# A change to a kernel

A Trainium2 kernel in raw Bass. Each change is traced through the code before it is run; then its result is given, and at the end why.

## The inputs

From the reference program:

~~~python
D_MODEL = 2048
BATCH = 1
SEQ = 256
DEPTH = 1
SSM_WIDTH = D_MODEL // 2
SSM_GROUP = 16
SSM_GROUPS = SSM_WIDTH // SSM_GROUP
SSM_STATE = 64
DT_MIN = 0.001
DT_MAX = 0.1
ATTN_HEADS = 8
HEAD_DIM = 128
ATTN_WIDTH = ATTN_HEADS * HEAD_DIM
MOBA_BLOCK = 256
MOBA_TOPK = 3
Q_BLOCK = 128
REL_BUCKETS = 32
REL_MAX_DIST = 128
D_FF = 4 * D_MODEL
N_MOD = 6
EPS = 1e-6
NEG_INF = -1e30
IN_WIDTH = SSM_WIDTH + 3 * ATTN_WIDTH + 2 * D_MODEL
D_RNN = 2048
N_RNN_BLOCKS = 8
RNN_BLOCK = D_RNN // N_RNN_BLOCKS
CONV_WIDTH = 4
LRU_C = 8.0
N_Q_HEADS = 32
N_KV_HEADS = 4
HEAD_DIM_2 = 64
Q_GROUP = N_Q_HEADS // N_KV_HEADS
WINDOW = 128
ATTN_BLOCK = 128
ROPE_THETA = 10000.0
D_FF_2 = 4 * D_MODEL
RMS_EPS = 1e-6
NEG_INF_2 = -1e30
IN_SPLITS = (D_RNN, D_RNN, N_Q_HEADS * HEAD_DIM_2, N_KV_HEADS * HEAD_DIM_2, N_KV_HEADS * HEAD_DIM_2, D_MODEL, D_MODEL)
IN_OFFSETS = tuple(int(o) for o in np.cumsum(IN_SPLITS)[:-1])
D_IN = int(sum(IN_SPLITS))
_drawn_inputs = setup_inputs
def setup_inputs(seed=0):
    out = dict(first_inputs(seed))
    for name, value in second_inputs(seed + 1).items():
        if name != "x":
            out[name + "_2"] = value
    return out
def setup_inputs(seed=0):
    import zlib
    import numpy as np
    out = dict(_drawn_inputs(seed))
    spreads = {}
    factors = {'rel_bias': 2.681,
     'norm_mix_g': 8.0,
     'ssm_a_re': 64.0,
     'ssm_a_im': 64.0,
     'ssm_log_dt': 64.0,
     'ssm_b_re': 64.0,
     'ssm_b_im': 64.0,
     'ssm_c_re': 64.0,
     'ssm_c_im': 64.0,
     'b_glu': 35.349,
     'norm_mlp_g': 5.078,
     'b_rg_a_2': 61.472,
     'b_rg_x_2': 8.0,
     'attn_sinks_2': 4.004,
     'conv_b_2': 3.519}
    for name, (base, spread) in spreads.items():
        noise = np.random.default_rng([zlib.crc32(name.encode()), seed]).standard_normal(out[name].shape)
        drawn = base * np.exp(spread * noise) if base else spread * noise
        out[name] = __import__('jax').numpy.asarray(drawn.astype(out[name].dtype))
    for name, factor in factors.items():
        out[name] = (out[name] * factor).astype(out[name].dtype)
    return out
~~~

## The kernel

This version passes the check below. Parts that the changes do not touch are left out, as marked.

~~~python
from contextlib import ExitStack
import math
import numpy as np
import concourse.bass as bass
from concourse import mybir
from concourse.alu_op_type import AluOpType as ALU
F32 = mybir.dt.float32
F32R = mybir.dt.float32r
I32 = mybir.dt.int32
ACT = mybir.ActivationFunctionType
AX = mybir.AxisListType.X
P = 128
T = 256
D = 2048
NEG = -1e30
RAWN = 4
# ... lines 17 to 45 left out
def constants():
    ident = np.eye(P, dtype=np.float32)
# ... lines 48 to 56 left out
    part = np.zeros((P, 4), np.float32)
    part[:, 0] = np.tile(inv.astype(np.float32), 4)
# ... lines 59 to 82 left out
    def at(self, name):
        return self.sem, self.value[name]
class Operand:
    def __init__(self, R, *blocks):
        self.R, self.blocks = R, blocks
    def hi(self, k, n=1):
        o = self.blocks[k // 8] * 4096 + (k % 8) * T
        return self.R[:, o:o + n * T]
    def lo(self, k, n=1):
        o = self.blocks[k // 8] * 4096 + 2048 + (k % 8) * T
        return self.R[:, o:o + n * T]
# ... lines 94 to 124 left out
def program(nc, ctx, I, out, scr_x, scr_b):
# ... lines 126 to 135 left out
    R = sb("R", [P, 16384], F32R)
    F = sb("F", [P, 24576])
    ident = sb("ident", [P, P])
# ... lines 139 to 142 left out
    part = sb("part", [P, 4])
# ... lines 144 to 147 left out
    PS = ctx.enter_context(nc.psum_tensor("PS", [P, 8, 512], F32))
    def fv(off, n):
        return F[:, off:off + n]
    def f3(off, k, n=T):
        return F[:, off:off + k * n].rearrange("p (k n) -> p k n", k=k)
    w2 = lambda n: I[n].rearrange("o a b -> (o a) b")
    rows = lambda n: I[n].rearrange("o (k p) -> (o k) p", p=P)
    XT, GA, GB, U, E0, STG, BB, SW, XN, LB, CT = 0, 0, 4096, 8192, 10240, 12288, 14336, 14336, 17408, 17408, 19456
    Q, K, V, BH, AW, GLT, XR, FFR = 10240, 12288, 14336, 16384, 18432, 20880, 10240, 0
    XC, Q2, KK, VN, ROT, VT, GW, AWK2, GT, O = 0, 4096, 14336, 15360, 16384, 18432, 17408, 20480, 14336, 4096
    S0, S1, S2, S3 = (fv(STG + 128 * i, 128) for i in range(4))
    ldt = fv(STG + 512, 2)
    relb, hot, negr = fv(STG + 516, 8), fv(STG + 524, 384), fv(STG + 908, 384)
    xn = f3(XN, 2, D)
# ... lines 162 to 168 stand in the diff
    C_C, C_G1, C_BADA = 0, 16, 32
    C_GM, C_GF, C_SD, C_BG = 128, 144, 160, 168
    C_PRE, C_POST, C_MPRE, C_MPOST, C_LAM = 176, 192, 208, 224, 240
# ... lines 172 to 219 left out
    h, h_b, yg, ys, ya, mg, h2, hid = (Operand(R, *b) for b in ((0, 1), (1,), (2,), (0,), (3,), (1, 2), (0, 3), (1, 2)))
# ... lines 221 to 229 left out
    vt, at, gt_ = Tally(), Tally(), Tally()
    v_once = Points(sem("v_once"), "ones", "eps", "eps2", "cact", "ldt", "mag_arg", "angle", "turn", "turn2", "f", "f2",
                    "bias", "gfp", "rstd1", "ct2", "ga0", "ga1", "ga2", "A2", "rstd2", "angle2", "rope", "lam", "spc", "ss2", "rstd3", "r1", "y", "rstd4",
                    "rs4", "ms", "msr", "rstdf")
    a_once = Points(sem("a_once"), "th", "cols", "dt", "mag", "sin", "std1", "b", "part0", "part1", "part2", "part3", "part4", "std2", "sin2", "lam", "std3", "std3b",
# ... lines 235 to 241 left out
    evac_a = {n: sem("a_" + n) for n in ("ga", "gb", "q", "k", "v", "hid", "gr", "gt", "wo")}
    evac_v = {n: sem("v_" + n) for n in ("u", "ps", "pa", "res1", "ff", "part", "res2", "hid", "conv", "rp", "ap", "o")}
    e_done = sem("e_done")
    bu_done, rot_done, scan_done, z_used, post_done, y_done = (sem(n) for n in (
        "bu_done", "rot_done", "scan_done", "z_used", "post_done", "y_done"))
    gelu_v, gelu_a, yg_ready = sem("gelu_v"), sem("gelu_a"), sem("yg_ready")
    bh_done, bh_copied, v_turned, v_copied = sem("bh_done"), sem("bh_copied"), sem("v_turned"), sem("v_copied")
    sc_done, max_done, exp_done, prob_done, pt_done, pt_copied, av_done, ya_hi, ya_ready = (sem(n) for n in (
        "sc_done", "max_done", "exp_done", "prob_done", "pt_done", "pt_copied", "av_done", "ya_hi", "ya_ready"))
    glu_t, glu_v, glu_hi, ys_ready = sem("glu_t"), sem("glu_v"), sem("glu_hi"), sem("ys_ready")
    mg_sum, mg_turned, mg_hi, mg_ready = sem("mg_sum"), sem("mg_turned"), sem("mg_hi"), sem("mg_ready")
# ... lines 253 to 269 left out
    def panel(name, i, W, k0, nkt, c0, operand, ready, freed, by_token=False):
        v = W.rearrange("(k p) n -> p k n", p=P)
        x = Panel(name, i, len(unit_src), nkt // 2, 2, operand, ready, freed, by_token)
        for u in range(nkt // 2):
            unit_src.append(v[:, k0 + 2 * u:k0 + 2 * u + 2, c0:c0 + 512])
            panel_of.append(x)
        panels.append(x)
        return x
    def rg_panel(name, p, W, freed):
        v = W.rearrange("o b (k p) j -> p (o b k) j", p=P)
        x = Panel(name, p, len(unit_src), 1, 4, xc, lambda k: (xc_ready, k // 4 + 1), freed)
        unit_src.append(v[:, 4 * p:4 * p + 4, :])
        panel_of.append(x)
        panels.append(x)
# ... lines 284 to 306 stand in the diff
        for ch in range(4):
            for i in range(4):
                j = c0 + 4 * ch + i
                panel("ff1", j, W1, 0, 16, ch * 2048 + i * 512, src, ready, (evac_v["hid"], j + 1))
            for i in range(4):
                panel(name2, 4 * ch + i, W2, ch * 16, 16, i * 512, hidden,
                      lambda k, j=c0 + 4 * ch: (hid_ready, j + k // 4 + 1), freed2(4 * ch + i), name2 == "o" or ch < 3)
    ffn(w2("w_ff1"), w2("w_ff2"), h2, lambda k: (h2_ready, k + 1), hid, 0, "ff2",
        lambda i: (evac_v["ff"], i + 1) if i < 12 else (evac_v["res2"], i - 11))
    for i in range(4):
        panel("conv", i, w_in2, 0, 16, i * 512, H if i > 1 else HU,
# ... lines 318 to 344 left out
    end_of = {(x.name, x.i): x.last for x in panels}
# ... lines 346 to 350 left out
        elif x.name in ("o", "conv") or x.name == "ff2" and x.i < 12:
# ... lines 352 to 354 left out
    def passed(name, i):
        return unit_done, end_of[name, i] + 1
# ... lines 357 to 389 left out
    at_unit = {u[1]: j for j, u in enumerate(units) if u[0] == "w"}
# ... lines 391 to 395 left out
    def prepared(n):
        if n < 0:
            return [at_ada[n + NADA]] + [at_unit[i] for i in EARLY.get(n + NADA, ())]
        if n < len(TAKEN):
            return []
        first = max(NSTART, at_unit[min(n - 1 + LOOK, NW - 1)] + 1)
        return range(first, at_unit[min(n + LOOK, NW - 1)] + 1)
# ... lines 403 to 407 left out
    rstd1 = PS[:, 4, T:2 * T]
    def norm_tile(k):
        return PS[:, ((2, 3, 5) if k < 8 else (5, 6, 7))[k % 8 % 3], 0:T]
# ... lines 411 to 417 stand in the diff
        t = time_of(j)
        places = [*range(RAWN), *(t[2] if t else ())]
        return places[j % len(places)]
    users = [[j for j in range(len(units)) if slot(j) == i] for i in range(STAGES)]
    nth = {j: n for u in users for n, j in enumerate(u)}
    def words(j):
        i = slot(j)
        return raw[:, i, :] if i < RAWN else time_of(j)[2][i]
# ... lines 426 to 451 left out
    def tensor_program():
        free = {b: (h_ready, 8) if b in (2, 3) else None for b in range(8)}
        def wait_bank(b):
            if free[b] is not None:
                pe.wait_ge(*free[b])
        def condition():
            pe.wait_ge(c_in, 32)
            pe.transpose(PS[:, 6, 0:16], S0[0:16, :], ident[0:16, 0:16]).then_inc(p_once.sem, 1)
# ... lines 460 to 465 left out
        def bias():
            pe.wait_ge(hot_in, 64)
            pe.wait_ge(*a_once.at("cols"))
# ... lines 469 to 485 left out
        def stats(point, src, made, read, bank=4):
# ... lines 487 to 598 left out
        def ssm():
            pe.wait_ge(m_copied, 8)
            for i in range(18):
                r = i - 2
                if r >= 0:
# ... lines 604 to 623 left out
                    t.then_inc(y_done, 1)
                    free[yb] = (yg_ready, ft + 1)
                if i < 16:
# ... lines 627 to 638 left out
                    free[4] = free[5] = (scan_done, i + 1)
                for p in range(4):
                    yield from ssm_pause(4 * i + p)
        def bias_tiles():
            pe.wait_ge(bias_in, 16 * 9)
            for i in range(4):
                wait_bank(4 + i % 2)
# ... lines 646 to 651 stand in the diff
            yield
            pe.wait_ge(mg_sum, n0 + i + 1)
            for b in range(2):
                bank = 4 + 2 * (i % 2) + b
                wait_bank(bank)
                for m in (2 * b, 2 * b + 1):
                    for j in range(2):
                        o = (m % 2) * T + j * P
                        t = pe.transpose(PS[:, bank, o:o + P], g[:, j, m * P:m * P + P], ident[:, :])
                free[bank] = (mg_ready, n0 + i + 1)
            t.then_inc(mg_turned, 1)
            yield
        def head(hd):
            w, ba = awv[:, hd % 3, :], 4 + hd % 3
            pt = w[:, 384:768]
            pe.wait_ge(evac_a["k"], hd // 4 + 1)
            wait_bank(ba)
            pe.matmul(PS[:, ba, 0:256], q3[:, hd, 128:256], k3[:, hd, :], start=True, stop=True)
            pe.matmul(PS[:, ba, 256:384], q3[:, hd, 0:128], k3[:, hd, 0:128], start=True, stop=True).then_inc(sc_done, 1)
            for i in range(5):
                yield
            pe.wait_ge(prob_done, hd + 1)
            for src, dst in ((256, 0), (0, 128), (128, 256)):
                t = pe.transpose(PS[:, ba, dst:dst + P], w[:, src:src + P], ident[:, :])
            t.then_inc(pt_done, 1)
            yield
# ... lines 678 to 684 stand in the diff
            free[ba] = (ya_ready, hd + 1)
            yield
        def stats3():
            yield
            pe.wait_ge(*v_once.at("ss2"))
            stats("stat3", ss2, v_once.at("ss2"), a_once.at("std3"))
            stats("stat3b", ss[:, :], (n_sum, SQ_WO), a_once.at("std3b"), 5)
        def swap_halves(i, n, dst):
# ... lines 693 to 699 left out
            free[4] = free[5] = (q_v, 3 * i + 1)
            yield
        def turn_v2():
            pe.wait_ge(q_a, 6)
            wait_bank(6)
            for m in range(2):
# ... lines 706 to 712 stand in the diff
            ba = (4 + 2 * r, 5 + 2 * r)
            w = aw2[:, r, :]
            s_, pt = w[:, 0:768], w[:, 768:1536]
            qt = Q2 + pr * T
            pe.wait_ge(q_v, 16)
            hs = [slice(64 * x, 64 * x + 64) for x in range(2)]
            for x in range(2):
                wait_bank(ba[x])
            for x in range(2):
                pe.matmul(PS[:, ba[x], 0:256], F[hs[x], qt + 128:qt + 256], F[hs[x], KK + kv * T:KK + kv * T + T], start=True, stop=True)
            for x in range(2):
                t = pe.matmul(PS[:, ba[x], 256:384], F[hs[x], qt:qt + 128], F[hs[x], KK + kv * T:KK + kv * T + 128], start=True, stop=True)
            t.then_inc(s2_done, 1)
            for i in range(4):
                yield
            pe.wait_ge(p2_done, pr + 1)
            for x in range(2):
                o = x * 384
                for src, dst in ((256, 0), (0, 128), (128, 256)):
                    t = pe.transpose(PS[:, ba[x], dst:dst + P], s_[:, o + src:o + src + P], ident[:, :])
            t.then_inc(t2_done, 1)
# ... lines 734 to 740 stand in the diff
                t = pe.matmul(PS[hs[x], ba[0], 128:256], fv(VN + 256 + kv * 64, 64), pt[:, 384 * x + 256:384 * x + 384], start=False, stop=True,
                              skip_group_check=True)
            t.then_inc(o2_done, 1)
            free[ba[0]] = free[ba[1]] = (o2_copied, pr + 1)
            yield
        def stats4b():
# ... lines 747 to 751 left out
            free[4] = v_once.at("rs4")
# ... lines 753 to 835 left out
        def unit_by_token(x, u, s):
            for kk in range(2):
# ... lines 838 to 840 left out
                for i in range(2):
                    o, first, end = PS[:, x.bank + i, :], k == 0, k == 2 * x.units - 1
                    hi, lo = (a[:, i * P:i * P + P] for a in (x.operand.hi(k), x.operand.lo(k)))
# ... lines 844 to 847 left out
        def side(n):
# ... lines 849 to 859 left out
            if n == NORM1[0]:
                free[5] = h_ready, 8
# ... lines 862 to 867 left out
            for g, t in enumerate(close_tick):
                if n == t:
                    new.append(acc_close(g, close_bank[g]))
            if n in ROW_CLOSE:
# ... lines 872 to 877 stand in the diff
                stats_by_tile("stat2", SQ_RES1 + 3, 0, a_once.at("std2"))
            if n == end_of["ff1", 15] + 3:
                new.append(turn_f())
            if n == end_of["ff2", 15] + 5:
                new.append(stats3())
            for i in range(4):
                if n == end_of["Q", i] + 1:
                    new.append(swap_halves(i, 4, fv(Q2 + 1024 * i, 1024)))
            if n == end_of["KV", 0]:
                new += [swap_halves(4, 2, fv(VT + 512, 512)), turn_v2()]
            new += [pair(pr) for pr in range(16) if n == PAIR_TICK[pr]]
            if n == end_of["wo2", 3]:
                stats_by_tile("stat4", SQ_WO + 3, 4, a_once.at("std4"))
            if n == end_of["ff1", 19] + 2:
                new.append(stats4b())
            if n == end_of["ff1", 19] + 6:
# ... lines 894 to 896 left out
    HEAD_TICK = [end_of["v", 0] + 2] * 3 + [end_of["v", 0] + 10] + [end_of["v", 1] + 2] * 3 + [end_of["v", 1] + 11]
    PAIR_TICK = [end_of["KV", 0] + 1 + 4 * (pr % 2) + 8 * (pr // 2) for pr in range(16)]
    SOFTPLUS_TICK = end_of["ff1", 4]
    def merges(n):
        x = ends.get(n)
# ... lines 902 to 908 stand in the diff
        def setup():
            for k in range(4):
                t = v.memset(xh_[k], 0.0)
# ... lines 912 to 916 left out
            v.wait_ge(*a_once.at("th"))
# ... lines 918 to 924 left out
        def angles():
            v.wait_ge(*a_once.at("dt"))
# ... lines 927 to 929 left out
            v.wait_ge(*a_once.at("sin"))
# ... lines 931 to 949 left out
        def inverse(std):
            v.wait_ge(*a_once.at(std))
            v.reciprocal(rstd[:, :], rstd[:, :]).then_inc(v_once.sem, 1)
        def parameters():
# ... lines 954 to 958 left out
            v.wait_ge(*a_once.at("mag"))
# ... lines 960 to 987 left out
            v.tensor_tensor(d_, d_, g_, ALU.subtract).then_inc(v_own, 1)
# ... lines 989 to 998 left out
            v.tensor_tensor(fr2, mag2, fr2, ALU.subtract).then_inc(v_own, 1)
# ... lines 1000 to 1011 left out
        def softplus():
# ... lines 1013 to 1018 left out
            v.wait_ge(*a_once.at("lam"))
# ... lines 1020 to 1064 left out
        def matrices_c():
# ... lines 1066 to 1079 left out
            c0, c1 = (by_t(fv(CT + 1024 * ci, 1024)) for ci in range(2))
            n0, n1 = (by_t(x) for x in ct2_)
# ... lines 1082 to 1120 left out
        def factor1():
            v.wait_ge(*a_once.at("std1"))
# ... lines 1123 to 1132 left out
        def ssm():
            for i in range(16):
# ... lines 1135 to 1152 left out
                v.tensor_tensor(bu[:, :, 1, :], bu[:, :, 1, :], z[:, :, 1, :], ALU.subtract).then_inc(v_own, 1)
# ... lines 1154 to 1162 left out
        def gelu(ft):
            yb = 6 + ft % 2
            x, g = ss[:, :], PS[:, yb, T:2 * T]
            v.wait_ge(y_done, 2 * ft + 2)
# ... lines 1167 to 1182 left out
            v.scalar_tensor_tensor(yg.lo(ft), g, 0.5, yg.hi(ft).bitcast(F32), ALU.mult, ALU.subtract).then_inc(yg_ready, 1)
        def head(hd):
# ... lines 1185 to 1187 left out
            v.wait_ge(sc_done, hd + 1)
            v.wait_ge(bh_copied, 4)
            if hd > 2:
                v.wait_ge(av_done, hd - 2)
            v.scalar_tensor_tensor(s_[:, 0:256], PS[:, ba, 0:256], SCALE1, bh[:, hd, :], ALU.mult, ALU.add).then_inc(v_own, 1)
            first = vt.one()
            v.scalar_tensor_tensor(s_[:, 256:384], PS[:, ba, 256:384], SCALE1, bh[:, hd, 128:256], ALU.mult, ALU.add).then_inc(v_own, 1)
# ... lines 1195 to 1201 left out
            v.wait_ge(exp_done, hd + 1)
# ... lines 1203 to 1208 left out
            v.wait_ge(ya_hi, hd + 1)
            v.tensor_tensor(ya.lo(hd), PS[:, ba, 0:256], ya.hi(hd).bitcast(F32), ALU.subtract).then_inc(ya_ready, 1)
        def glu(p, x):
# ... lines 1212 to 1214 left out
            for half in range(2):
# ... lines 1216 to 1219 left out
                v.tensor_tensor(t_, yg.hi(k, 2).bitcast(F32), yg.lo(k, 2).bitcast(F32), ALU.add).then_inc(v_own, 1)
# ... lines 1221 to 1223 left out
            v.scalar_tensor_tensor(ys.lo(4 * p, 4), full, 0.5, ys.hi(4 * p, 4).bitcast(F32), ALU.mult, ALU.subtract).then_inc(ys_ready, 1)
# ... lines 1225 to 1227 left out
        def both_halves(x):
            i = x.i
            v.wait_ge(*passed(x.name, i))
            if x.name == "u":
                if i == 0:
                    v.wait_ge(acc_turned, 2)
                v.wait_ge(*a_once.at("part%d" % i))
                v.tensor_tensor(fv(U + 1024 * i, 1024), banks(x), half_sum(i), ALU.add).then_inc(evac_v["u"], 1)
            else:
# ... lines 1237 to 1239 left out
                v.wait_ge(*a_once.at("part%d" % (2 + i)))
                v.tensor_tensor(fv(GA + 1024 * i, 1024), banks(x), half_sum(2 + i), ALU.add).then_inc(v_once.sem, 1)
            yield
        def gate1(x, off, done):
            g = fv(off + 1024 * x.i, 1024)
            v.wait_ge(*passed(x.name, x.i))
            if x.name == "ps":
                v.wait_ge(evac_a["ga"], x.i + 1)
            v.scalar_tensor_tensor(g, g, 1.0, banks(x), ALU.add, ALU.mult).then_inc(done, 1)
            yield
        def gate2(x, off, off1, done, made, op, n0):
            g = fv(off + 1024 * x.i, 1024)
            v.wait_ge(*passed(x.name, x.i))
            v.wait_ge(evac_a["gb" if x.name == "pa" else "gt"], x.i + 1)
            v.wait_ge(made, 4)
# ... lines 1255 to 1264 stand in the diff
            if done is evac_v["res1"]:
                v.wait_ge(x2_in[p], 16)
                v.wait_ge(*modacc_at(2, 1))
            else:
                v.wait_ge(evac_v["part"], p + 1)
# ... lines 1270 to 1280 left out
        def add_squares(p, n0):
            sq = sqt.rearrange("p (k n) -> p n k", k=4)
            v.wait_ge(n_sq, n0 + p + 1)
            if p == 0:
                v.tensor_reduce(ss[:, :], sq, AX, ALU.add).then_inc(n_sum, 1)
            else:
                v.tensor_reduce(sumt, sq, AX, ALU.add).then_inc(v_own, 1)
                v.wait_ge(v_own, vt.one())
                v.wait_ge(n_sum, n0 + p)
                v.tensor_tensor(ss[:, :], ss[:, :], sumt, ALU.add).then_inc(n_sum, 1)
        def added_f(x):
            p = x.i % 4
            full, o = PS[:, x.bank:x.bank + 2, :], Of[:, :, p * 512:p * 512 + 512]
            v.wait_ge(*passed("ff2", x.i))
# ... lines 1295 to 1300 left out
        def residual_part():
            v.wait_ge(*modacc_at(5, 1))
            v.wait_ge(evac_v["res1"], 4)
            for q in range(4):
# ... lines 1305 to 1309 left out
                t.then_inc(evac_v["part"], 1)
                yield
                yield
        def norm2():
# ... lines 1314 to 1317 left out
            for n in range(10):
# ... lines 1319 to 1323 left out
                if n > 1:
                    for q in (2 * n - 4, 2 * n - 3):
                        v.wait_ge(n_hi, q + 1)
                        v.scalar_tensor_tensor(h2.lo(q), strip(q), mod[:, 48 + q:49 + q], h2.hi(q).bitcast(F32),
                                               ALU.add, ALU.subtract).then_inc(h2_ready, 1)
# ... lines 1329 to 1332 left out
        def hidden(x, op):
            j = x.i
            r = ffr[:, j % 2, :]
            v.wait_ge(evac_a["hid"], j + 1)
# ... lines 1337 to 1343 left out
            v.tensor_tensor(op.lo(k, 4), r, op.hi(k, 4).bitcast(F32), ALU.subtract).then_inc(hid_ready, 1)
        def rope_tables():
# ... lines 1346 to 1354 left out
            v.wait_ge(*a_once.at("sin2"))
# ... lines 1356 to 1360 left out
        def before_norm3(p):
            yield
            yield
            for m in range(4):
                k = 4 * p + m
                v.wait_ge(hu_hi, k + 1)
                v.scalar_tensor_tensor(HU.lo(k), xr3[:, k, :], gfp[:, k:k + 1], HU.hi(k).bitcast(F32), ALU.mult, ALU.subtract).then_inc(hu_ready, 1)
# ... lines 1368 to 1511 left out
        def pair(pr):
            r, kv = pr % 2, pr // 4
            ba = (4 + 2 * r, 5 + 2 * r)
            w = aw2[:, r, :]
            s_ = w[:, 0:768]
            mx, es_, sm = w[:, 1536:1540], w[:, 1540:1544], w[:, 1544:1548]
            yield
            v.wait_ge(s2_done, pr + 1)
            v.wait_ge(rope_in, 64)
            if pr > 1:
                v.wait_ge(o2_done, pr - 1)
            for x in range(2):
                o = x * 384
                v.scalar_tensor_tensor(s_[:, o:o + 256], PS[:, ba[x], 0:256], 0.125, msk, ALU.mult, ALU.add)
                t = v.scalar_tensor_tensor(s_[:, o + 256:o + 384], PS[:, ba[x], 256:384], 0.125, msk[:, 128:256], ALU.mult, ALU.add)
            t.then_inc(v_own, 1)
            v.wait_ge(v_own, vt.one())
            for x in range(2):
                o = x * 384
                v.tensor_reduce(mx[:, 2 * x:2 * x + 1], s_[:, o:o + 256], AX, ALU.max)
                t = v.tensor_reduce(mx[:, 2 * x + 1:2 * x + 2], s_[:, o + 256:o + 384], AX, ALU.max)
            t.then_inc(v_own, 1)
            v.wait_ge(v_own, vt.one())
            skb = sink[:, 2 * pr:2 * pr + 2].unsqueeze(2).broadcast_to([P, 2, 2])
            two = lambda a: a.rearrange("p (a b) -> p a b", a=2)
            v.tensor_tensor(two(mx), two(mx), skb, ALU.max).then_inc(v_own, 1)
            v.wait_ge(v_own, vt.one())
            v.tensor_tensor(two(es_), skb, two(mx), ALU.subtract)
            v.tensor_scalar(mx, mx, -1.0, None, ALU.mult).then_inc(m2_done, 1)
            yield
            yield
            v.wait_ge(x2_done, pr + 1)
            v.tensor_tensor(sm, sm, es_, ALU.add).then_inc(v_own, 1)
            v.wait_ge(v_own, vt.one())
            v.reciprocal(sm, sm).then_inc(v_own, 1)
            v.wait_ge(v_own, vt.one())
            for x in range(2):
                o = x * 384
                v.tensor_scalar(s_[:, o:o + 256], s_[:, o:o + 256], sm[:, 2 * x:2 * x + 1], None, ALU.mult)
                t = v.tensor_scalar(s_[:, o + 256:o + 384], s_[:, o + 256:o + 384], sm[:, 2 * x + 1:2 * x + 2], None, ALU.mult)
            t.then_inc(p2_done, 1)
# ... lines 1553 to 1758 left out
    def scalar_program():
        a = act
        def setup():
            a.dma_start(ident[:, :], I["c_ident"]).then_inc(c_in, 16)
# ... lines 1763 to 1768 left out
            a.activation(th_c, PS[:, 6, 0:16], ACT.Tanh, scale=0.5).then_inc(a_once.sem, 1)
        def columns():
# ... lines 1771 to 1773 left out
            t.then_inc(a_once.sem, 1)
            a.wait_ge(*a_once.at("cols"))
            a.activation(dt_, col(C_LD, 32), ACT.Exp).then_inc(a_once.sem, 1)
            a.wait_ge(*v_once.at("mag_arg"))
            a.activation(mag, a_, ACT.Exp).then_inc(a_once.sem, 1)
            a.wait_ge(*v_once.at("angle"))
            a.activation(es, th_, ACT.Sin)
            a.activation(ec, th_, ACT.Sin, scale=0.5).then_inc(a_once.sem, 1)
        def x_copies():
            for f2 in range(8):
                a.wait_ge(x_turned, f2 + 1)
                a.copy(fv(XT + f2 * 512, 512), PS[:, 4 + f2 % 3, :]).then_inc(x_copied, 1)
# ... lines 1786 to 1796 left out
        def b_copy():
            a.wait_ge(*p_once.at("b"))
            a.copy(fv(BB, 1024), PS[:, 5:7, :].rearrange("p a n -> p (a n)")).then_inc(a_once.sem, 1)
# ... lines 1800 to 1812 left out
        def deviation(point):
            made = {"std1": (sq_used, 4), "std2": p_once.at("stat2"), "std4": p_once.at("stat4")}[point]
            a.wait_ge(*made)
            a.activation(rstd[:, :], PS[:, 4, 0:T], ACT.Sqrt, scale=1.0 / D, bias=eps[:, 0:1]).then_inc(a_once.sem, 1)
        def lambda_exp():
            yield
            a.wait_ge(*v_once.at("lam"))
            a.activation(lam10, lam10, ACT.Exp).then_inc(a_once.sem, 1)
# ... lines 1821 to 1829 left out
        def matrices():
# ... lines 1831 to 1833 left out
            for m, ci in ((lb2, 0), (lb2, 1), (lb, 0), (lb, 1)):
                for half in range(2):
                    n += 1
                    a.wait_ge(m_turned, n)
                    a.copy(m[:, ci, 4 * half:4 * half + 4, :], PS[:, 5 + half, :].rearrange("p (a n) -> p a n", a=4)).then_inc(m_copied, 1)
                    yield
                yield
        def matrices_c():
            n = 8
            for ci in range(2):
                for half in range(2):
                    n += 1
                    a.wait_ge(m_turned, n)
                    a.copy(ct[:, ci, 4 * half:4 * half + 4, :], PS[:, 5 + half, :].rearrange("p (a n) -> p a n", a=4)).then_inc(m_copied, 1)
# ... lines 1848 to 1851 left out
            a.copy(fv(SW, 256), PS[:, 6, 0:256]).then_inc(m_copied, 1)
        def norm1(q):
            for n in range(8):
                k = 8 * q + n
                a.wait_ge(n1_scaled, k + 1)
                a.activation(h.hi(k), norm_tile(k), ACT.Identity, bias=mod[:, k:k + 1]).then_inc(n1_hi, 1)
# ... lines 1858 to 1860 left out
        def copied(x, dst, done):
            a.wait_ge(*passed(x.name, x.i))
            a.copy(dst, banks(x)).then_inc(done, 1)
        def tanh_half(x, dst, done):
            a.wait_ge(*passed(x.name, x.i))
            a.activation(dst, banks(x), ACT.Tanh, scale=0.5).then_inc(done, 1)
        def gelu(ft):
# ... lines 1868 to 1870 left out
            a.activation(g, ss[:, :], ACT.Square, scale=math.sqrt(GELU_A)).then_inc(gelu_a, 1)
# ... lines 1872 to 1874 left out
            a.activation(g, g, ACT.Tanh, scale=GELU_C).then_inc(gelu_a, 1)
            yield
            yield
            a.wait_ge(gelu_v, 3 * ft + 3)
            a.activation(yg.hi(ft), g, ACT.Copy, scale=0.5).then_inc(gelu_a, 1)
        def bias_tiles():
            for i in range(4):
# ... lines 1882 to 1890 stand in the diff
            yield
            yield
            a.wait_ge(max_done, hd + 1)
            a.activation(s_[:, 0:256], s_[:, 0:256], ACT.Exp, bias=mx[:, 0:1], accum_out=sm[:, 0:1])
# ... lines 1895 to 1897 left out
            a.wait_ge(pt_done, hd + 1)
            a.copy(pt, PS[:, ba, 0:384]).then_inc(pt_copied, 1)
            for i in range(3):
                yield
            a.wait_ge(av_done, hd + 1)
            a.activation(ya.hi(hd), PS[:, ba, 0:256], ACT.Copy).then_inc(ya_hi, 1)
        def glu(p, x):
            full = banks(x)
            a.wait_ge(*passed("glu", p))
            for m in range(4):
                k = 4 * p + m
                f = full[:, m * T:m * T + T]
                t = a.activation(f, f, ACT.Tanh, scale=0.5, bias=hbg[:, k:k + 1])
            t.then_inc(glu_t, 1)
# ... lines 1912 to 1917 stand in the diff
            a.wait_ge(mg_turned, n0 + x.i + 1)
            a.activation(op.hi(4 * x.i, 4), turned_bank(x.i), ACT.Copy, scale=0.5).then_inc(mg_hi, 1)
        def squares(src, n0, p):
            if n0 + p:
                a.wait_ge(n_sum, n0 + p)
            if n0 == SQ_RES2 and p:
                a.wait_ge(hu_sum, p)
# ... lines 1925 to 1932 left out
        def norm2():
            deviation("std2")
            a.wait_ge(*modacc_at(3, 1))
            for n in range(10):
                if 0 < n < 9:
                    for q in (2 * n - 2, 2 * n - 1):
                        a.wait_ge(n_scaled, q + 1)
                        a.activation(h2.hi(q), strip(q), ACT.Identity, bias=mod[:, 48 + q:49 + q]).then_inc(n_hi, 1)
                if n > 4:
                    yield
        def low_sums(x, dst, done):
            a.copy(dst.rearrange("p (k n) -> p k n", k=4), PS[:, x.bank:x.bank + 4, T:2 * T]).then_inc(done, 1)
        def hidden(x, op, name2):
            j = x.i
            r = ffr[:, j % 2, :]
            a.wait_ge(*passed("ff1", j))
# ... lines 1949 to 1954 left out
            if ch:
                a.wait_ge(*passed(name2, 4 * ch - 1))
            a.activation(op.hi(4 * (j % 4), 4), r, ACT.Copy).then_inc(hid_hi, 1)
        def rope_sines():
            a.wait_ge(*v_once.at("angle2"))
            a.activation(cosb, sinb, ACT.Sin, scale=0.5)
            a.activation(sinb, sinb, ACT.Sin).then_inc(a_once.sem, 1)
            warm_sqrt()
        def before_norm3(p):
# ... lines 1964 to 1967 left out
            for m in range(4):
                k = 4 * p + m
                a.activation(HU.hi(k), xr3[:, k, :], ACT.Copy, scale=gfp[:, k:k + 1]).then_inc(hu_hi, 1)
# ... lines 1971 to 1983 left out
            a.activation(rstd[:, :], PS[:, 4, 0:T], ACT.Sqrt, scale=1.0 / D, bias=eps2).then_inc(a_once.sem, 1)
            a.wait_ge(*p_once.at("stat3b"))
            a.activation(r1, PS[:, 5, 0:T], ACT.Sqrt, scale=1.0 / D, bias=eps[:, 0:1]).then_inc(a_once.sem, 1)
            yield
            for n in range(10):
                if 0 < n < 9:
                    for q in (2 * n - 2, 2 * n - 1):
                        a.wait_ge(n3_scaled, q + 1)
                        a.activation(H.hi(q), strip(q), ACT.Copy).then_inc(n3_hi, 1)
                yield
        def convolve(x):
# ... lines 1995 to 1997 left out
            else:
                a.wait_ge(*passed("conv", p))
# ... lines 2000 to 2009 left out
            a.wait_ge(*passed("conv", 1))
            a.activation(xc.hi(4 * p, 4), fv(XC + 1024 * p, 1024), ACT.Copy).then_inc(xc_hi, 1)
        def gate_a(x):
            p, full = x.i, banks(x)
            a.wait_ge(*passed("rg_a", p))
# ... lines 2015 to 2030 left out
        def gate_x(x):
            p, full = x.i, banks(x)
            a.wait_ge(*passed("rg_x", p))
# ... lines 2034 to 2038 left out
        def gelu2(x):
            p, full = x.i, banks(x)
            a.wait_ge(*passed("yr", p))
# ... lines 2042 to 2047 left out
            a.activation(gY, gY, ACT.Tanh, scale=GELU_C).then_inc(yr_a, 1)
# ... lines 2049 to 2051 left out
            a.activation(xc.hi(4 * p, 4), gY, ACT.Copy).then_inc(yr_a, 1)
        def keys_values(x):
            full = banks(x)
            a.wait_ge(*passed("KV", 0))
            a.wait_ge(rx_v, 4)
# ... lines 2057 to 2063 stand in the diff
            ba = (4 + 2 * r, 5 + 2 * r)
            w = aw2[:, r, :]
            s_, pt = w[:, 0:768], w[:, 768:1536]
            mx, es_, sm = w[:, 1536:1540], w[:, 1540:1544], w[:, 1544:1548]
            yield
            yield
            a.wait_ge(m2_done, pr + 1)
            a.activation(es_, es_, ACT.Exp)
            for x in range(2):
                o = x * 384
                a.activation(s_[:, o:o + 256], s_[:, o:o + 256], ACT.Exp, bias=mx[:, 2 * x:2 * x + 1], accum_out=sm[:, 2 * x:2 * x + 1])
                t = a.activation(s_[:, o + 256:o + 384], s_[:, o + 256:o + 384], ACT.Exp, bias=mx[:, 2 * x + 1:2 * x + 2],
                                 accum_out=sm[:, 2 * x + 1:2 * x + 2])
            t.then_inc(x2_done, 1)
            for i in range(3):
                yield
            a.wait_ge(t2_done, pr + 1)
            for x in range(2):
                t = a.copy(pt[:, x * 384:x * 384 + 384], PS[:, ba[x], 0:384])
            t.then_inc(t2_copied, 1)
            yield
            yield
            a.wait_ge(o2_done, pr + 1)
            a.copy(fv(Q2 + pr * T, 256), PS[:, ba[0], 0:256]).then_inc(o2_copied, 1)
        def merged(i):
            a.wait_ge(o2_copied, 4 * i + 4)
            a.wait_ge(*passed("rp", 3))
            a.activation(YA.hi(4 * i, 4), fv(Q2 + 1024 * i, 1024), ACT.Copy).then_inc(YA_hi, 1)
        def wo_evac(x):
            p, full = x.i, banks(x)
            a.wait_ge(*passed("wo2", p))
# ... lines 2095 to 2103 left out
            t.then_inc(evac_a["wo"], 1)
        def norm4():
            deviation("std4")
            def high(p):
                if p:
                    a.wait_ge(n4_add, p)
                for k in range(4 * p, 4 * p + 4):
                    if p == 0:
                        a.wait_ge(n4_v, k + 1)
                    a.activation(H2.hi(k), xr3[:, k, :], ACT.Copy, scale=gmp[:, k:k + 1]).then_inc(n4_hi, 1)
# ... lines 2114 to 2126 left out
        def turned_x():
            for j in range(8):
                i, q = j % 2, j // 2
                a.wait_ge(f_turned, j + 1)
                a.copy(Xt[:, i, q * 512:q * 512 + 512], PS[:, 4 + j % 4, :]).then_inc(f_copied, 1)
# ... lines 2132 to 2138 left out
        def finale():
            a.wait_ge(*v_once.at("ms"))
            a.activation(rsf, rsf, ACT.Sqrt, scale=1.0 / D, bias=eps[:, 0:1]).then_inc(a_once.sem, 1)
        def main(n):
            if n == -NADA:
                setup()
            for j in prepared(n):
                if units[j][0] == "w":
# ... lines 2147 to 2150 left out
                    a.activation(whi[:, i % SPN, :], words(j), ACT.Copy).then_inc(hi_done, 1)
# ... lines 2152 to 2204 left out
        def once(f, *args):
            f(*args)
            yield
        def first_q(x):
            for e in range(4):
                yield
            a.wait_ge(y_done, 16)
            copied(x, fv(Q, 1024), evac_a["q"])
        def gate_a1(x):
# ... lines 2214 to 2216 left out
            a.wait_ge(*v_once.at("ga%d" % x.i))
            a.activation(g, g, ACT.Tanh, scale=0.5).then_inc(evac_a["ga"], 1)
        def evacuation(x):
            i = x.i
            if x.name == "part":
                a.wait_ge(*passed("part", i))
                a.copy(half_sum(i), banks(x)).then_inc(a_once.sem, 1)
            elif x.name == "ga" and i < 3:
                return [gate_a1(x)]
            elif x.name == "ga":
                a.wait_ge(x_saved, 16)
                tanh_half(x, fv(GA + 1024 * i, 1024), evac_a["ga"])
            elif x.name == "gb":
# ... lines 2230 to 2245 stand in the diff
                    squares(fv(XR + 1024 * i, 1024), SQ_RES1, i)
                else:
                    a.wait_ge(n_sum, SQ_RES1 + 3)
                    last_squares(fv(XR + 3072, 1024), [(last_res, 1), (last_res, 2), (last_res, 3), (evac_v["res1"], 4)])
            elif x.name == "ff1":
                return [hidden(x, hid if i < 16 else HID, "ff2" if i < 16 else "o")]
            elif x.name == "ff2" and i > 11:
                return [before_norm3(i - 12)]
            elif x.name == "conv":
                return [convolve(x)]
            elif x.name == "rg_a":
# ... lines 2257 to 2282 left out
    def pool_program():
# ... lines 2284 to 2306 left out
        def e_tables():
            for half in range(2):
                Ec, Es = f3(ebase[half], 16, HALF), f3(ebase[half] + 2048, 16, HALF)
                tt = 16 * half
                if half:
                    g.wait_ge(bias_saved, 16)
                    g.wait_ge(*a_once.at("cols"))
# ... lines 2314 to 2320 left out
                for e in range(7):
# ... lines 2322 to 2325 left out
                    for q in range(0, 16, per):
                        c_, s_ = Ec[:, q:q + per, :], Es[:, q:q + per, :]
                        cn, sn = (v[:, :, m:m + 1].broadcast_to([P, per, cnt]) for v in (c_, s_))
                        c0, s0 = c_[:, :, 1:1 + cnt], s_[:, :, 1:1 + cnt]
# ... lines 2330 to 2333 left out
                        g.tensor_tensor(c1, c0, cn, ALU.mult).then_inc(g_own, 1)
                        g.wait_ge(g_own, gt_.one())
                        g.tensor_tensor(c1, c1, A, ALU.subtract).then_inc(g_own, 1)
# ... lines 2337 to 2350 left out
        def ssm():
# ... lines 2352 to 2354 left out
            for i in range(17):
                m = i - 1
                if m >= 0:
# ... lines 2358 to 2362 left out
                    if m > 1:
                        g.wait_ge(y_done, m - 1)
# ... lines 2365 to 2373 left out
        def bias_loads():
            g.wait_ge(y_done, 16)
            g.wait_ge(bias_saved, 16)
            g.dma_start(fv(AW + 2320, P), I["c_swap"][:, P:2 * P]).then_inc(bias_in, 16)
            for hd in range(8):
                src = bass.AP(tensor=scr_b.tensor, offset=scr_b.offset + hd * 384, ap=[[1, P], [1, T]])
                g.dma_start(fv(AW + hd * T, T), src).then_inc(bias_in, 16)
# ... lines 2381 to 2441 left out
~~~

## The check

Each version is built for the chip and then run in the instruction-level simulator with its race detector on. The run must end, and the outputs must be finite and agree with the reference within bounds. A version can fail by a data race, a semaphore race, a deadlock, NaN or inf, wrong values, a read of memory that it has not written, or a refusal by the build. The simulator fills memory that was never written with NaN and refuses most reads of bytes that still belong to an earlier tile. The race detector takes semaphore waits and drains, with what follows from them, as order. Queue order serves between TensorE's matmuls and transposes, except in the row-tile case below; on another engine it does not order a compute instruction's write after an earlier compute instruction's read, whatever the distance. It also counts as data races, when nothing orders them, two engines on one PSUM bank and 32-partition quadrant, reads included; two matmuls from different row tiles of one tiling mode into one bank and quadrant; and two Pool instructions in which different Q7 cores both read or both write the same 16 partitions, the cores being counted from each operand's start partition. A wait on an engine's compute instruction covers its earlier compute instructions. Most reads of SBUF or PSUM bytes last written under another tensor's name are refused, padding included.

## Change 1, to the kernel above

~~~diff
--- before.py
+++ after.py
@@ -162,7 +162,7 @@
     csr = f3(BB + 1024, 2, 512)
     bnat, bsr = fv(XN, 2048), F[:, BB:BB + 1024].rearrange("p (q c t) -> p q c t", q=16, c=2)
     X3, u3, xr3, xc3, O3 = f3(XT, 16), f3(U, 8), f3(XR, 16), f3(XC, 16), f3(O, 16)
-    q3, k3, bh, vn = f3(Q, 8), f3(K, 8), f3(BH, 8), f3(U, 2, 1024)
+    q3, k3, v3, bh, vn = f3(Q, 8), f3(K, 8), f3(V, 8), f3(BH, 8), f3(U, 2, 1024)
     lb = F[:, LB:LB + 2048].rearrange("p (c f s) -> p c f s", c=2, f=8)
     ct = F[:, CT:CT + 2048].rearrange("p (c f s) -> p c f s", c=2, f=8)
     ffr = F[:, FFR:FFR + 2048].rearrange("p (r n) -> p r n", r=2)
@@ -284,23 +284,23 @@
     w_in, w_in2 = w2("w_in"), w2("w_in_2")
     by_h, by_h_b = (lambda k: (h_ready, k + 1)), (lambda k: (h_ready, k + 9))
     for i in range(5):
-        panel("part", i, w_in, 0, 8, i * 512 if i < 2 else 4096 + (i - 2) * 512, h, by_h, a_once.at("part%d" % i), i > 1)
+        panel("part", i, w_in, 0, 8, i * 512 if i < 2 else 4096 + (i - 2) * 512, h, by_h, a_once.at("part%d" % i))
     for i in range(2):
         panel("u", i, w_in, 8, 8, i * 512, h_b, by_h_b, (evac_v["u"], i + 1))
     for i in range(3):
-        panel("ga", i, w_in, 8, 8, 4096 + i * 512, h_b, by_h_b, v_once.at("ga%d" % i), True)
-    panel("ga", 3, w_in, 0, 16, 4096 + 1536, h, by_h, (evac_a["ga"], 4), True)
+        panel("ga", i, w_in, 8, 8, 4096 + i * 512, h_b, by_h_b, v_once.at("ga%d" % i))
+    panel("ga", 3, w_in, 0, 16, 4096 + 1536, h, by_h, (evac_a["ga"], 4))
     for i in range(4):
-        panel("gb", i, w_in, 0, 16, 6144 + i * 512, h, by_h, (evac_a["gb"], i + 1), True)
+        panel("gb", i, w_in, 0, 16, 6144 + i * 512, h, by_h, (evac_a["gb"], i + 1))
     for i in range(2):
         for name, c0 in (("q", 1024), ("k", 2048), ("v", 3072)):
-            panel(name, i, w_in, 0, 16, c0 + i * 512, h, by_h, (evac_a[name], i + 1), name == "v")
+            panel(name, i, w_in, 0, 16, c0 + i * 512, h, by_h, (evac_a[name], i + 1))
     for i in range(2):
         panel("glu", i, w2("w_glu"), 0, 8, i * 512, yg, lambda k: (yg_ready, k + 1), (ys_ready, i + 1))
     for i in range(4):
-        panel("ps", i, w2("w_proj_ssm"), 0, 8, i * 512, ys, lambda k: (ys_ready, k // 4 + 1), (evac_v["ps"], i + 1), True)
+        panel("ps", i, w2("w_proj_ssm"), 0, 8, i * 512, ys, lambda k: (ys_ready, k // 4 + 1), (evac_v["ps"], i + 1))
     for i in range(4):
-        panel("pa", i, w2("w_proj_attn"), 0, 8, i * 512, ya, lambda k: (ya_ready, k + 1), (evac_v["pa"], i + 1), True)
+        panel("pa", i, w2("w_proj_attn"), 0, 8, i * 512, ya, lambda k: (ya_ready, k + 1), (evac_v["pa"], i + 1))
     for i in range(4):
         panel("w_out", i, w2("w_out"), 0, 16, i * 512, mg, lambda k: (mg_ready, k // 4 + 1), (evac_v["res1"], i + 1))
     def ffn(W1, W2, src, ready, hidden, c0, name2, freed2):
@@ -411,7 +411,8 @@
     pair = lambda i, a, b: {i: fv(a, 1024), i + 1: fv(b, 1024)}
     tables, outputs = pair(RAWN, E0, E0 + 1024), pair(RAWN + 2, CT, CT + 1024)
     more = ((0, NXN, tables, None), (NXN, NWIDE, {**tables, **outputs}, (x_copied, 8)), (NWIDE, NSTART, outputs, (x_copied, 8)),
-            (at_unit[104], at_unit[440], pair(RAWN, V, V + 1024), (y_done, 16)))
+            (at_unit[104], at_unit[117], pair(RAWN, K + 1024, V + 1024), (y_done, 16)),
+            (at_unit[137], at_unit[440], pair(RAWN, V, V + 1024), (v_turned, 4)))
     def time_of(j):
         return next((t for t in more if t[0] <= j < t[1]), None)
     def slot(j):
@@ -646,6 +647,15 @@
                 pe.matmul(PS[:, 4 + i % 2, :], fv(AW + 2320, P), fv(AW + i * 512, 512), start=True, stop=True).then_inc(bh_done, 1)
                 free[4 + i % 2] = (bh_copied, i + 1)
                 yield
+        def turn_v(g):
+            pe.wait_ge(evac_a["v"], g + 1)
+            for i in range(2):
+                wait_bank(7)
+                for hd in range(4 * g, 4 * g + 4):
+                    t = pe.transpose(PS[:, 7, (hd % 4) * P:(hd % 4) * P + P], v3[:, hd, i * P:i * P + P], ident[:, :])
+                t.then_inc(v_turned, 1)
+                free[7] = (v_copied, 2 * g + i + 1)
+                yield
         def turn_merged(i, off, n0):
             g = f3(off + 1024 * i, 2, 512)
             yield
@@ -678,7 +688,7 @@
             yield
             vh = slice(hd * P, hd * P + P)
             pe.wait_ge(pt_copied, hd + 1)
-            pe.wait_ge(evac_a["v"], hd // 4 + 1)
+            pe.wait_ge(v_copied, 2 * (hd // 4) + 2)
             pe.matmul(PS[:, ba, 0:256], vn[:, 0, vh], pt[:, 0:256], start=True, stop=False, skip_group_check=True)
             pe.matmul(PS[:, ba, 128:256], vn[:, 1, vh], pt[:, 256:384], start=False, stop=True,
                       skip_group_check=True).then_inc(av_done, 1)
@@ -706,7 +716,7 @@
                 for i in range(2):
                     t = pe.transpose(PS[:, 6, i * T + m * P:i * T + m * P + P], fv(VT + m * T + i * P, P), ident[:, :])
             t.then_inc(v_turned, 1)
-            free[6] = (v_copied, 1)
+            free[6] = (v_copied, 5)
             yield
         def pair(pr):
             r, kv = pr % 2, pr // 4
@@ -734,7 +744,7 @@
             yield
             yield
             pe.wait_ge(t2_copied, pr + 1)
-            pe.wait_ge(v_copied, 1)
+            pe.wait_ge(v_copied, 5)
             for x in range(2):
                 pe.matmul(PS[hs[x], ba[0], 0:256], fv(VN + kv * 64, 64), pt[:, 384 * x:384 * x + 256], start=True, stop=False, skip_group_check=True)
             for x in range(2):
@@ -872,6 +882,9 @@
                 new.append(row_close(ROW_CLOSE.index(n)))
             if n == end_of["k", 0] + 2:
                 new.append(bias_tiles())
+            for i in range(2):
+                if n == end_of["v", i] + 2:
+                    new.append(turn_v(i))
             new += [head(hd) for hd in range(8) if n == HEAD_TICK[hd]]
             new += [turn_merged(*m) for m in merges(n)]
             if n == end_of["w_out", 3]:
@@ -902,7 +915,7 @@
         return [(x.i, *TURNED[x.name])] if x is not None and x.name in TURNED else []
     def turned_bank(i):
         return PS[:, 4 + 2 * (i % 2):6 + 2 * (i % 2), :].rearrange("p a n -> p (a n)")
-    TURNED = {"pa": (GB, 0), "ap": (GT, 4)}
+    TURNED = {"ap": (GT, 4)}
     MERGE_TICK = [end_of["rp", 3] + t for t in (1, 2, 3, 5)]
     def vector_program():
         v = vec
@@ -1255,10 +1268,10 @@
             v.scalar_tensor_tensor(g, g, 1.0, banks(x), ALU.add, ALU.mult).then_inc(done, 1)
             v.wait_ge(done, x.i + 1)
             v.tensor_tensor(g, g, fv(off1 + 1024 * x.i, 1024), ALU.add).then_inc(mg_sum, 1)
-            for e in range(3):
+            for e in range(3 if n0 else 1):
                 yield
             v.wait_ge(mg_hi, n0 + x.i + 1)
-            v.scalar_tensor_tensor(op.lo(4 * x.i, 4), turned_bank(x.i), 0.5, op.hi(4 * x.i, 4).bitcast(F32), ALU.mult, ALU.subtract).then_inc(mg_ready, 1)
+            v.scalar_tensor_tensor(op.lo(4 * x.i, 4), turned_bank(x.i) if n0 else g, 0.5, op.hi(4 * x.i, 4).bitcast(F32), ALU.mult, ALU.subtract).then_inc(mg_ready, 1)
         def residual(x, gate, done, n0):
             full, p = banks(x), x.i % 4
             v.wait_ge(*passed(x.name, x.i))
@@ -1882,9 +1895,13 @@
                 a.wait_ge(bh_done, i + 1)
                 a.copy(fv(BH + i * 512, 512), PS[:, 4 + i % 2, :]).then_inc(bh_copied, 1)
                 yield
-        def values(x):
-            a.wait_ge(*passed("v", x.i))
-            a.copy(vn[:, :, x.i * 512:x.i * 512 + 512], PS[:, x.bank:x.bank + 2, :]).then_inc(evac_a["v"], 1)
+        def turned_v(g):
+            for i in range(3):
+                yield
+            for i in range(2):
+                a.wait_ge(v_turned, 2 * g + i + 1)
+                a.copy(vn[:, i, g * 512:g * 512 + 512], PS[:, 7, :]).then_inc(v_copied, 1)
+                yield
         def head(hd):
             w, ba = awv[:, hd % 3, :], 4 + hd % 3
             s_, pt, mx, sm = w[:, 0:384], w[:, 384:768], w[:, 768:770], w[:, 770:772]
@@ -1912,6 +1929,9 @@
             for half in range(2):
                 a.wait_ge(glu_v, 2 * p + half + 1)
                 a.activation(ys.hi(4 * p + 2 * half, 2), full[:, half * 512:half * 512 + 512], ACT.Copy, scale=0.5).then_inc(glu_hi, 1)
+        def gate_hi_flat(x):
+            a.wait_ge(mg_sum, x.i + 1)
+            a.activation(mg.hi(4 * x.i, 4), fv(GB + 1024 * x.i, 1024), ACT.Copy, scale=0.5).then_inc(mg_hi, 1)
         def gate_hi(x, op, n0):
             for e in range(3):
                 yield
@@ -2057,7 +2077,7 @@
             a.copy(fv(VT + 512, 512), full[:, 0:512]).then_inc(q_a, 1)
             a.copy(fv(VT, 512), full[:, 512:1024]).then_inc(q_a, 1)
             yield
-            a.wait_ge(v_turned, 1)
+            a.wait_ge(v_turned, 5)
             a.copy(fv(VN, 512), PS[:, 6, :]).then_inc(v_copied, 1)
         def pair(pr):
             r = pr % 2
@@ -2230,16 +2250,16 @@
                 if i == 0:
                     a.wait_ge(z_used, 8)
                 tanh_half(x, fv(GB + 1024 * i, 1024), evac_a["gb"])
-            elif x.name in ("q", "k"):
+            elif x.name in ("q", "k", "v"):
                 if x.name == "q" and i == 0:
                     return [first_q(x)]
-                copied(x, fv({"q": Q, "k": K}[x.name] + 1024 * i, 1024), evac_a[x.name])
-            elif x.name == "v":
-                values(x)
+                copied(x, fv({"q": Q, "k": K, "v": V}[x.name] + 1024 * i, 1024), evac_a[x.name])
+                if x.name == "v":
+                    return [turned_v(i)]
             elif x.name == "glu":
                 glu(i, x)
             elif x.name == "pa":
-                return [gate_hi(x, mg, 0)]
+                return [once(gate_hi_flat, x)]
             elif x.name == "w_out":
                 if i < 3:
                     a.wait_ge(evac_v["res1"], i + 1)
~~~

### Trace

1. Hunks in order.
- `v3 = f3(V, 8)`: a view of F 14336..16384.
- `part` 2-4, `ga`, `gb`, `v`, `ps` and `pa` lose `by_token`, so their results are [feature, token].
- `more`: the pair V, V+1024 for 104..440 under `(y_done, 16)` becomes K+1024, V+1024 for 104..117, then V, V+1024 for 137..440 under `(v_turned, 4)`.
- New PE `turn_v(g)`: bank 7, `v_turned`, `v_copied`. `head` waits `v_copied`. The `turn_v2` and `pair` thresholds rise to 5.
- `side` starts `turn_v` at `end_of["v", i] + 2`.
- `TURNED` loses `"pa"`.
- Vector `gate2`: for `n0` = 0 it uses one yield and reads `g`, not `turned_bank`.
- Scalar: `values` becomes `turned_v`, `gate_hi_flat` is new, `keys_values` waits `v_turned` 5, and `evacuation` calls the new bodies.

2. Unit numbers. `part` takes 5*4 = 20, `u` ends at 28, `ga` 0-2 at 40, `ga` 3 at 48, `gb` at 80. Then q0 is 80..87, k0 88..95, v0 96..103, q1 104..111, k1 112..119, v1 120..127, `glu` 128..135, `ps` 136..151, `pa` 152..167, `w_out` 168..199.

3. Does staging in K+1024 (13312..14336) meet a live buffer? k0 is copied to 12288..13312 and k1 to 13312..14336, the latter only after `passed("k", 1)`, unit 119. Words staged there belong to units up to 116, which are converted before their matmuls. v0 fills 14336..15360, now outside the pair; v1 fills 15360..16384 after unit 127. The earlier contents, the tail of `negr` (to 13580) and possibly E tables, precede the y matmuls, and the load point is `(y_done, 16)`. The last `gelu` waits `y_done` at 2*7+2 = 16, so 16 is the full count. No overlap is visible.

4. Does staging from 137 overwrite V while it is live? `turn_v(0)` raises `v_turned` to 1 and 2, `turn_v(1)` to 3 and 4. Four means all of `v3` has been read. LOOK and the load waits are in left-out lines, so whether conversion of unit 137 can block the scalar queue before `v_turned` 4 is not decided here. PE reaches that count around tick 130, seven ticks before unit 137.

5. Bank 7 in `turn_v`. Trip g=0, i=0: `wait_bank(7)` sees `(yg_ready, 8)` from y bank 7 at ft=7, so `gelu` has finished with bank 7 and with `u3`, whose bytes `vn` takes. Four 128-column transposes fill 512 fp32 columns, one bank. `free[7] = (v_copied, 1)`. Trip i=1 waits for that copy. g=1 waits `v_copied` 2, then 3. The scalar side waits `v_turned` 1, 2, 3, 4 and copies to `vn[:, i, g*512:...]`. Token half i and heads 4g..4g+3 agree with `vn[:, 0, vh]` in `head`. `head(0)` waits 2 and `head(4)` waits 4, both exact.

6. Second-layer use of these semaphores. `turn_v2` makes `v_turned` 5, the scalar waits 5 and makes `v_copied` 5, and `pair` and `free[6]` wait 5. Both offsets were moved with the four new increments.

7. First merge, `pa`, i=0. Vector: `scalar_tensor_tensor` on `g`, a wait on `done`, then the add with `mg_sum` 1. `gate_hi_flat` waits `mg_sum` 1, writes `mg.hi(0, 4)` and raises `mg_hi` to 1. Vector waits `mg_hi` 1 and reads `g`: its own write is covered through the scalar, since `mg_hi` follows `mg_sum`. Both `g` and `mg.lo(0, 4)` are [P, 1024], and the layout is now by feature, as `w_out` needs. At i=3 `mg_sum`, `mg_hi` and `mg_ready` are 4. Blocks 1 and 2 of R held `h_b` and `yg`; `passed` for `pa` comes after the `v` and `glu` matmuls. This half closes.

8. Which count did `pa` also advance before? `turn_merged` has `t.then_inc(mg_turned, 1)`. It is started only by `new += [turn_merged(*m) for m in merges(n)]`, and the printed return of `merges` requires `x.name in TURNED`. With `"pa"` gone, no `pa` panel runs it, so `mg_turned` stays 0 through the first layer, where it used to reach 4.

9. Who waits on `mg_turned`? Scalar `gate_hi(x, op, n0)` still has `a.wait_ge(mg_turned, n0 + x.i + 1)`; the diff adds a function just above and leaves this line. Its `pa` call is replaced by `gate_hi_flat`. What remains is the `ap` merge, described by `TURNED = {"ap": (GT, 4)}`, so n0 = 4. The scalar's `ap` call is in a left-out line. Could its n0 be 0? The same function raises `mg_hi`, and vector `gate2` waits `mg_hi` at `n0 + x.i + 1`. In the version before, `mg_turned` was already 4 at that point, so an n0 of 0 would have been met by the `pa` transposes and would have ordered nothing. The passing code therefore needs 4 there.

10. Running `ap` by hand. i=0: vector raises `mg_sum` to 5, PE `turn_merged(0, GT, 4)` waits `mg_sum` 5 and raises `mg_turned` to 1. Scalar waits `mg_turned` 5. i=1 could make 2, and i=3, the last, 4. Before the change the values were 5, 6, 7, 8. Only four increments exist (2048/512 panels), so 5 is never reached on any schedule.

11. What stops with it. Scalar never raises `mg_hi` to 5, so vector's `mg_hi` wait holds and `mg_ready` stays at 4. PE for i=2 also waits on banks 4 and 5, freed by `(mg_ready, 5)`, which never comes. The weight conversions queued behind the scalar wait stop as well. `v_turned` and `v_copied` were renumbered for their added increments; `mg_turned` lost four and its wait was not lowered.

12. Ranking. Nothing printed earlier gives a race: the new accesses in steps 3, 5 and 7 each have a wait, and the only open point, LOOK in step 4, would be a deadlock too. The unmet `mg_turned` wait in the second layer's merge is certain. The forecast is that the run hangs with scalar, vector and tensor waiting on one another.

Verdict before the run: it deadlocks (chance of passing: 5 in 100).

### Result

The version deadlocked.

~~~text
DeadlockException: Deadlock detected!
simulate(): machine quiescent with 12 timeline(s) still parked — deadlock:
  Core 0: ACT waits for PE, PE waits for DVE, DVE waits for ACT.
  Core 0: ACT is stuck at I-32177 (Activation, kernel.py:1939): mg_turned (Sem198) is 1 and must be >= 5. PE I-18890 (Matmult, kernel.py:670) would add 1, but comes 60 instructions after I-18820, where PE is stuck; 2 more instructions would add to it. What has yet to be added would bring it only to 4.
  Core 0: PE is stuck at I-18820 (EventSemaphore, just before kernel.py:854): lo_done (Sem109) is 678 and must be >= 679. DVE I-28327 (TensorTensor, kernel.py:1686) would add 1, but comes 1 instruction after I-28325, where DVE is stuck; 305 more instructions would add to it.
  Core 0: DVE is stuck at I-28325 (TensorScalarPtr, kernel.py:1274): mg_hi (Sem199) is 4 and must be >= 5. ACT I-32177 (Activatio
~~~

## Trying a fix

Steps 8 to 11 found it: ACT's wait in `gate_hi` wants `mg_turned` 5, and the message gives 1 now, 4 at most. `TURNED` losing `"pa"` set it off. The repair is the threshold `x.i + 1`; DVE's `mg_hi` 5 and PE's `lo_done` 679 follow.

~~~diff
--- before.py
+++ after.py
@@ -1936,5 +1936,5 @@
             for e in range(3):
                 yield
-            a.wait_ge(mg_turned, n0 + x.i + 1)
+            a.wait_ge(mg_turned, x.i + 1)
             a.activation(op.hi(4 * x.i, 4), turned_bank(x.i), ACT.Copy, scale=0.5).then_inc(mg_hi, 1)
         def squares(src, n0, p):
~~~

The `ap` merges raise `mg_turned` from 1 to 4, so thresholds 1 to 4 each count exactly the transposes of their own merge. `mg_sum`, `mg_hi` and `mg_ready` still receive four increments from `pa`, so their `n0` stays right. Remaining risks are a left-out wait on `mg_turned`, or a race or wrong value that the stop hid, such as in the new staging areas. Neither shows in the printed lines, so a pass is likely. Chance of passing: 88 in 100.

The patched version passed the check.

The pass confirms that the one threshold was the only fault the check meets with these inputs; the patched version was not run on a chip. The patch cures the fault: each copy still waits for its own transposes, and neither an overlap nor any part of the change is given up. No other printed line waits on `mg_turned`. The new staging areas and `turn_v` passed together; no run tested them alone.

## Why change 1 failed

The deciding rule is arithmetic in the code: a wait above the sum of all increments to its semaphore cannot be met in any order. Before the change the four `pa` transposes supplied the offset, so the second layer's waits met their own transposes. A chip would hang too; the Trainium skill's "Debugging Trainium Hangs" lists unsatisfiable semaphore waits among the causes.

The trace in hindsight. The forecast was right, and by the real cause. Steps 8 to 10 decided it, and they hold.

Step 9 inferred n0 = 4 for the scalar's `ap` call, which stands in a left-out line; the message's "must be >= 5" confirms it for the first panel. Step 11 foresaw conversions queued behind the scalar; the message shows PE held by `lo_done` through DVE.

Step 4 left LOOK open, since its lines are not printed. The patched version keeps the 137..440 staging under `(v_turned, 4)`, and the check found no deadlock or race there. The lines that steps 3, 5, 6 and 7 examined also stand in the patched version.

To carry over. When one use of a shared semaphore loses or gains increments, recount every later wait on it, including offset forms such as `n0 + x.i + 1` in helpers that the diff does not touch, and test each counter separately, since its companions may keep the old offset.
